# Retimed weight-tile measure/convert schedule and final-norm steps around the query/key projection loop

A Trainium2 kernel in raw Bass, reviewed for correctness before it was run.

## The reference

~~~python
import jax, jax.numpy as jnp
from jax import lax
import numpy as np
import math
D_MODEL = 1024
BATCH = 1
SEQ = 1024
DEPTH = 1
D_MIX = D_MODEL
D_A = D_MIX // 2
D_B = D_MIX - D_A
CHUNK = 128
H_A = 4
HD_A = D_A // H_A
H_B = 4
HD_B = D_B // H_B
CONV_W = 31
D_FF = 4 * D_MODEL
IN_COLS = 2 * D_A + 2 * D_B
EPS = 1e-6
def rms_norm(x, g):
    xf = x.astype(jnp.float32)
    y = xf * lax.rsqrt(jnp.mean(xf * xf, axis=-1, keepdims=True) + EPS)
    return (y * g.astype(jnp.float32)).astype(x.dtype)
def layer_norm(x, g, b):
    xf = x.astype(jnp.float32)
    mu = jnp.mean(xf, axis=-1, keepdims=True)
    var = jnp.mean(jnp.square(xf - mu), axis=-1, keepdims=True)
    y = (xf - mu) * lax.rsqrt(var + EPS)
    return (y * g.astype(jnp.float32) + b.astype(jnp.float32)).astype(x.dtype)
def spatial_gating(u_a, v_a, ln_g, ln_b, w_s, b_s):
    bsz, seq, _ = u_a.shape
    u = jax.nn.gelu(u_a, approximate=False)
    v = layer_norm(jax.nn.gelu(v_a, approximate=False), ln_g, ln_b)
    v = v.reshape(bsz, seq // CHUNK, CHUNK, H_A, HD_A)
    mask = jnp.tril(jnp.ones((CHUNK, CHUNK), dtype=w_s.dtype))
    w = w_s * mask[None]
    mixed = jnp.einsum('hts,bcshd->bcthd', w, v)
    mixed = mixed + jnp.transpose(b_s)[None, None, :, :, None]
    return u * mixed.reshape(bsz, seq, D_A)
def conformer_conv(val_b, gate_b, conv_w, conv_b, ln_g, ln_b):
    bsz, seq, _ = val_b.shape
    g = val_b * jax.nn.sigmoid(gate_b)
    c = lax.conv_general_dilated(
        g, conv_w[:, None, :].astype(g.dtype),
        window_strides=(1,), padding=[(CONV_W - 1, 0)],
        dimension_numbers=('NWC', 'WIO', 'NWC'),
        feature_group_count=D_B)
    c = c + conv_b
    c = layer_norm(c.reshape(bsz, seq, H_B, HD_B),
                   ln_g.reshape(H_B, HD_B), ln_b.reshape(H_B, HD_B))
    return jax.nn.silu(c).reshape(bsz, seq, D_B)
def first_inputs(seed: int = 0) -> dict:
    key = jax.random.key(seed)
    ks = jax.random.split(key, 20)
    f32 = jnp.float32
    nrm = lambda k, shape, scale: jax.random.normal(k, shape, f32) * scale
    return {
        "x": jax.random.normal(ks[0], (BATCH, SEQ, D_MODEL), f32),
        "norm1_g": 1.0 + nrm(ks[1], (DEPTH, D_MODEL), 0.05),
        "w_in": nrm(ks[2], (DEPTH, D_MODEL, IN_COLS), D_MODEL ** -0.5),
        "sgu_ln_g": 1.0 + nrm(ks[3], (DEPTH, D_A), 0.05),
        "sgu_ln_b": nrm(ks[4], (DEPTH, D_A), 0.02),
        "sgu_w": nrm(ks[5], (DEPTH, H_A, CHUNK, CHUNK), CHUNK ** -0.5),
        "sgu_b": 1.0 + nrm(ks[6], (DEPTH, H_A, CHUNK), 0.1),
        "conv_w": nrm(ks[7], (DEPTH, CONV_W, D_B), CONV_W ** -0.5),
        "conv_b": nrm(ks[8], (DEPTH, D_B), 0.02),
        "conv_ln_g": 1.0 + nrm(ks[9], (DEPTH, D_B), 0.05),
        "conv_ln_b": nrm(ks[10], (DEPTH, D_B), 0.02),
        "w_out": nrm(ks[11], (DEPTH, D_MIX, D_MODEL), D_MIX ** -0.5),
        "norm2_g": 1.0 + nrm(ks[12], (DEPTH, D_MODEL), 0.05),
        "w_ff1": nrm(ks[13], (DEPTH, D_MODEL, D_FF), D_MODEL ** -0.5),
        "w_ff2": nrm(ks[14], (DEPTH, D_FF, D_MODEL), D_FF ** -0.5),
        "final_g": 1.0 + nrm(ks[15], (D_MODEL,), 0.05),
    }
def first_block(x, norm1_g, w_in, sgu_ln_g, sgu_ln_b, sgu_w, sgu_b, conv_w, conv_b,
              conv_ln_g, conv_ln_b, w_out, norm2_g, w_ff1, w_ff2, final_g):
    for l in range(DEPTH):
        h = rms_norm(x, norm1_g[l])
        proj = jnp.einsum('bsd,dc->bsc', h, w_in[l])
        u_a = proj[..., :D_A]
        v_a = proj[..., D_A:2 * D_A]
        val_b = proj[..., 2 * D_A:2 * D_A + D_B]
        gate_b = proj[..., 2 * D_A + D_B:]
        a_out = spatial_gating(u_a, v_a, sgu_ln_g[l], sgu_ln_b[l], sgu_w[l], sgu_b[l])
        b_out = conformer_conv(val_b, gate_b, conv_w[l], conv_b[l],
                               conv_ln_g[l], conv_ln_b[l])
        mix = jnp.concatenate([a_out, b_out], axis=-1)
        x = x + jnp.einsum('bsc,cd->bsd', mix, w_out[l])
        h = rms_norm(x, norm2_g[l])
        f = jnp.square(jax.nn.relu(jnp.einsum('bsd,df->bsf', h, w_ff1[l])))
        x = x + jnp.einsum('bsf,fd->bsd', f, w_ff2[l])
    return rms_norm(x, final_g)
DEPTH_2 = 2
N_A_LAYERS = DEPTH_2 // 2
N_B_LAYERS = DEPTH_2 - N_A_LAYERS
QB = 128
DA_HEAD_DIM = 64
DA_HEADS = D_MODEL // (2 * DA_HEAD_DIM)
DA_QK = DA_HEADS * 2 * DA_HEAD_DIM
DA_V = DA_HEADS * 2 * DA_HEAD_DIM
DA_IN = 2 * DA_QK + DA_V + DA_V
LAMBDA_INIT = tuple(0.8 - 0.6 * math.exp(-0.3 * l) for l in range(N_A_LAYERS))
SB_HEAD_DIM = 64
SB_HEADS = D_MODEL // SB_HEAD_DIM
SB_W = SB_HEADS * SB_HEAD_DIM
SB_IN = SB_W + SB_W
ROPE_THETA = 500000.0
ROT_DIM = DA_HEAD_DIM // 4
RMS_EPS = 1e-6
def _rms(x, g):
    xf = x.astype(jnp.float32)
    y = xf * lax.rsqrt(jnp.mean(xf * xf, axis=-1, keepdims=True) + RMS_EPS)
    return (y * g.astype(jnp.float32)).astype(x.dtype)
def _rope_partial(t, pos):
    half = ROT_DIM // 2
    inv = jnp.power(jnp.float32(ROPE_THETA), -jnp.arange(half, dtype=jnp.float32) / half)
    ang = pos.astype(jnp.float32)[:, None] * inv[None, :]
    cos = jnp.cos(ang)[None, :, None, :]
    sin = jnp.sin(ang)[None, :, None, :]
    t1 = t[..., :half].astype(jnp.float32)
    t2 = t[..., half:ROT_DIM].astype(jnp.float32)
    rot = jnp.concatenate([t1 * cos - t2 * sin, t1 * sin + t2 * cos], axis=-1)
    return jnp.concatenate([rot.astype(t.dtype), t[..., ROT_DIM:]], axis=-1)
def _to_blocks(t):
    b, s, h, d = t.shape
    return t.reshape(b, s // QB, QB, h, d).transpose(1, 0, 3, 2, 4)
def _from_blocks(o):
    nb, b, h, qb, e = o.shape
    return o.transpose(1, 0, 3, 2, 4).reshape(b, nb * qb, h, e)
def _diff_attention(q1, q2, k1, k2, v, lam):
    s_len = q1.shape[1]
    kpos = jnp.arange(s_len)
    scale = DA_HEAD_DIM ** -0.5
    def block(args):
        i, qb1, qb2 = args
        qpos = i * QB + jnp.arange(QB)
        mask = kpos[None, :] <= qpos[:, None]
        def probs(qb, k):
            s = jnp.einsum('bhqd,bshd->bhqs', qb, k).astype(jnp.float32) * scale
            return jax.nn.softmax(jnp.where(mask, s, -jnp.inf), axis=-1)
        a = probs(qb1, k1) - lam * probs(qb2, k2)
        return jnp.einsum('bhqs,bshe->bhqe', a.astype(v.dtype), v)
    nb = s_len // QB
    o = lax.map(block, (jnp.arange(nb), _to_blocks(q1), _to_blocks(q2)))
    return _from_blocks(o)
def _stick_breaking(q, k, v):
    s_len = q.shape[1]
    kpos = jnp.arange(s_len)
    scale = SB_HEAD_DIM ** -0.5
    def block(args):
        i, qb = args
        qpos = i * QB + jnp.arange(QB)
        mask = kpos[None, :] < qpos[:, None]
        z = jnp.einsum('bhqd,bshd->bhqs', qb, k).astype(jnp.float32) * scale
        log_beta = jax.nn.log_sigmoid(z)
        log_1mb = jnp.where(mask, jax.nn.log_sigmoid(-z), 0.0)
        suffix = lax.cumsum(log_1mb, axis=3, reverse=True) - log_1mb
        a = jnp.where(mask, jnp.exp(log_beta + suffix), 0.0)
        return jnp.einsum('bhqs,bshe->bhqe', a.astype(v.dtype), v)
    nb = s_len // QB
    o = lax.map(block, (jnp.arange(nb), _to_blocks(q)))
    return _from_blocks(o)
def _diff_layer(x, pos, norm_g, w_in, w_out, q_norm, k_norm, lq1, lk1, lq2, lk2,
                subln, lambda_init):
    b, s, _ = x.shape
    h = _rms(x, norm_g)
    proj = h @ w_in
    q, k, v, g = jnp.split(proj, [DA_QK, 2 * DA_QK, 2 * DA_QK + DA_V], axis=-1)
    q = q.reshape(b, s, DA_HEADS, 2, DA_HEAD_DIM)
    k = k.reshape(b, s, DA_HEADS, 2, DA_HEAD_DIM)
    v = v.reshape(b, s, DA_HEADS, 2 * DA_HEAD_DIM)
    qs = [_rope_partial(_rms(q[:, :, :, c], q_norm), pos) for c in range(2)]
    ks = [_rope_partial(_rms(k[:, :, :, c], k_norm), pos) for c in range(2)]
    lam = (jnp.exp(jnp.sum(lq1.astype(jnp.float32) * lk1.astype(jnp.float32)))
           - jnp.exp(jnp.sum(lq2.astype(jnp.float32) * lk2.astype(jnp.float32)))
           + lambda_init)
    o = _diff_attention(qs[0], qs[1], ks[0], ks[1], v, lam)
    o = _rms(o, subln) * (1.0 - lambda_init)
    o = o.reshape(b, s, DA_V) * jax.nn.silu(g)
    return x + o @ w_out
def _shared_kv(x, kv_norm, w_kv):
    b, s, _ = x.shape
    kv = _rms(x, kv_norm) @ w_kv
    k, v = jnp.split(kv, [SB_W], axis=-1)
    return (k.reshape(b, s, SB_HEADS, SB_HEAD_DIM), v.reshape(b, s, SB_HEADS, SB_HEAD_DIM))
def _sb_layer(x, k, v, norm_g, w_in, w_out):
    b, s, _ = x.shape
    proj = _rms(x, norm_g) @ w_in
    q, g = jnp.split(proj, [SB_W], axis=-1)
    o = _stick_breaking(q.reshape(b, s, SB_HEADS, SB_HEAD_DIM), k, v)
    o = o.reshape(b, s, SB_W) * jax.nn.silu(g)
    return x + o @ w_out
def second_inputs(seed: int = 0) -> dict:
    key = jax.random.key(seed)
    ks = jax.random.split(key, 20)
    f32 = jnp.float32
    nrm = lambda k, shape, scale: jax.random.normal(k, shape, f32) * scale
    gain = lambda k, shape: 1.0 + 0.02 * jax.random.normal(k, shape, f32)
    return {
        "x": jax.random.normal(ks[0], (BATCH, SEQ, D_MODEL), f32),
        "a_norm": gain(ks[1], (N_A_LAYERS, D_MODEL)),
        "a_w_in": nrm(ks[2], (N_A_LAYERS, D_MODEL, DA_IN), D_MODEL ** -0.5),
        "a_w_out": nrm(ks[3], (N_A_LAYERS, DA_V, D_MODEL), DA_V ** -0.5),
        "a_q_norm": gain(ks[4], (N_A_LAYERS, DA_HEAD_DIM)),
        "a_k_norm": gain(ks[5], (N_A_LAYERS, DA_HEAD_DIM)),
        "a_lq1": nrm(ks[6], (N_A_LAYERS, DA_HEAD_DIM), 0.1),
        "a_lk1": nrm(ks[7], (N_A_LAYERS, DA_HEAD_DIM), 0.1),
        "a_lq2": nrm(ks[8], (N_A_LAYERS, DA_HEAD_DIM), 0.1),
        "a_lk2": nrm(ks[9], (N_A_LAYERS, DA_HEAD_DIM), 0.1),
        "a_subln": gain(ks[10], (N_A_LAYERS, 2 * DA_HEAD_DIM)),
        "kv_norm": gain(ks[11], (D_MODEL,)),
        "w_kv": nrm(ks[12], (D_MODEL, 2 * SB_W), D_MODEL ** -0.5),
        "b_norm": gain(ks[13], (N_B_LAYERS, D_MODEL)),
        "b_w_in": nrm(ks[14], (N_B_LAYERS, D_MODEL, SB_IN), D_MODEL ** -0.5),
        "b_w_out": nrm(ks[15], (N_B_LAYERS, SB_W, D_MODEL), SB_W ** -0.5),
    }
def second_block(x, a_norm, a_w_in, a_w_out, a_q_norm, a_k_norm, a_lq1, a_lk1, a_lq2,
              a_lk2, a_subln, kv_norm, w_kv, b_norm, b_w_in, b_w_out):
    pos = jnp.arange(x.shape[1])
    shared_k = None
    shared_v = None
    for layer in range(DEPTH_2):
        if layer < N_A_LAYERS:
            x = _diff_layer(x, pos, a_norm[layer], a_w_in[layer], a_w_out[layer],
                            a_q_norm[layer], a_k_norm[layer], a_lq1[layer], a_lk1[layer],
                            a_lq2[layer], a_lk2[layer], a_subln[layer], LAMBDA_INIT[layer])
        else:
            if layer == N_A_LAYERS:
                shared_k, shared_v = _shared_kv(x, kv_norm, w_kv)
            j = layer - N_A_LAYERS
            x = _sb_layer(x, shared_k, shared_v, b_norm[j], b_w_in[j], b_w_out[j])
    return x
def setup_inputs(seed=0):
    out = dict(first_inputs(seed))
    for name, value in second_inputs(seed + 1).items():
        if name != "x":
            out[name + "_2"] = value
    return out
def reference(
    x, norm1_g, w_in, sgu_ln_g, sgu_ln_b, sgu_w, sgu_b, conv_w, conv_b, conv_ln_g, conv_ln_b,
    w_out, norm2_g, w_ff1, w_ff2, final_g, a_norm_2, a_w_in_2, a_w_out_2, a_q_norm_2,
    a_k_norm_2, a_lq1_2, a_lk1_2, a_lq2_2, a_lk2_2, a_subln_2, kv_norm_2, w_kv_2, b_norm_2,
    b_w_in_2, b_w_out_2,
):
    x = first_block(
        x, norm1_g, w_in, sgu_ln_g, sgu_ln_b, sgu_w, sgu_b, conv_w, conv_b, conv_ln_g,
        conv_ln_b, w_out, norm2_g, w_ff1, w_ff2, final_g,
    )
    return second_block(
        x, a_norm_2, a_w_in_2, a_w_out_2, a_q_norm_2, a_k_norm_2, a_lq1_2, a_lk1_2, a_lq2_2,
        a_lk2_2, a_subln_2, kv_norm_2, w_kv_2, b_norm_2, b_w_in_2, b_w_out_2,
    )
_drawn_inputs = setup_inputs
def setup_inputs(seed=0):
    import zlib
    import numpy as np
    out = dict(_drawn_inputs(seed))
    spreads = {}
    factors = {'sgu_ln_g': 3.856,
     'sgu_ln_b': 8.0,
     'conv_ln_b': 4.939,
     'a_norm_2': 4.021,
     'a_q_norm_2': 8.0,
     'a_k_norm_2': 8.0,
     'a_lq1_2': 7.542,
     'a_lk1_2': 5.4,
     'a_lk2_2': 4.772,
     'a_subln_2': 6.245,
     'kv_norm_2': 7.005,
     'b_norm_2': 7.102}
    for name, (base, spread) in spreads.items():
        noise = np.random.default_rng([zlib.crc32(name.encode()), seed]).standard_normal(out[name].shape)
        drawn = base * np.exp(spread * noise) if base else spread * noise
        out[name] = __import__('jax').numpy.asarray(drawn.astype(out[name].dtype))
    for name, factor in factors.items():
        out[name] = (out[name] * factor).astype(out[name].dtype)
    return out
~~~

## The kernel before

This version passed the check below.

Parts that the change does not touch are left out, as marked.

~~~python
import math
from contextlib import ExitStack
import concourse.bass as bass
from concourse import mybir
F32 = mybir.dt.float32
F16 = mybir.dt.float16
BF16 = mybir.dt.bfloat16
I32 = mybir.dt.int32
ALU = mybir.AluOpType
ACT = mybir.ActivationFunctionType
AX = mybir.AxisListType
P = 128
S = 1024
D = 1024
NT = S // P
EPS = 1e-6
TAPS = 31
PAD = TAPS - 1
LAM0 = 0.8 - 0.6
NEG = -1.0e36
TINY = 1.0e-30
EXPONENT = 0x7F800000
ROWS = {"norm1": 0, "norm2": 8, "final_g": 16, "a_norm_2": 24, "kv_norm_2": 32, "b_norm_2": 40,
        "conv_b": 48, "conv_ln_g": 52, "conv_ln_b": 56}
LINE = {"sgu_ln_g": (0, 512), "sgu_ln_b": (512, 512), "a_q_norm_2": (1024, 64), "a_k_norm_2": (1088, 64),
        "a_lq1_2": (1152, 64), "a_lk1_2": (1216, 64), "a_lq2_2": (1280, 64), "a_lk2_2": (1344, 64),
        "a_subln_2": (1408, 128)}
NORM = {"norm1": 0, "norm2": 1, "a_norm_2": 3, "kv_norm_2": 4, "b_norm_2": 5}
# ... lines 29 to 56 left out
    def activation(self, *a, **k):
        return self.engine.activation(*a, **k) if self.engine else Nothing()
    def copy(self, *a):
        return self.engine.copy(*a) if self.engine else Nothing()
    def memset(self, *a):
        return self.engine.memset(*a) if self.engine else Nothing()
    def tensor_copy(self, *a):
        return self.engine.tensor_copy(*a) if self.engine else Nothing()
    def tensor_tensor(self, *a):
        return self.engine.tensor_tensor(*a) if self.engine else Nothing()
    def tensor_scalar(self, *a):
        return self.engine.tensor_scalar(*a) if self.engine else Nothing()
    def scalar_tensor_tensor(self, out, in0, scalar, in1, op0, op1):
        if not self.engine:
            return Nothing()
        return self.engine.scalar_tensor_tensor(out=out, in0=in0, scalar=scalar, in1=in1, op0=op0, op1=op1)
    def tensor_tensor_reduce(self, *a):
        return self.engine.tensor_tensor_reduce(*a) if self.engine else Nothing()
    def tensor_tensor_scan(self, *a):
        return self.engine.tensor_tensor_scan(*a) if self.engine else Nothing()
    def tensor_reduce(self, *a, **k):
        return self.engine.tensor_reduce(*a, **k) if self.engine else Nothing()
    def reciprocal(self, *a):
        return self.engine.reciprocal(*a) if self.engine else Nothing()
    def bn_stats(self, *a):
        return self.engine.bn_stats(*a) if self.engine else Nothing()
    def bn_aggr(self, *a):
        return self.engine.bn_aggr(*a) if self.engine else Nothing()
    def partition_all_reduce(self, *a):
        return self.engine.partition_all_reduce(*a) if self.engine else Nothing()
class Banks:
    def __init__(self, ps):
        self.aps = [ps[:, 512 * i:512 * i + 512] for i in range(8)]
        self.turn, self.place, self.held, self.before, self.emptied = 0, {}, {}, {}, {}
        self.among = range(8)
    def again(self):
        self.turn, self.held = 0, {}
    def take(self, key):
        i = self.among[self.turn % len(self.among)]
        self.turn += 1
        return self.take_at(key, i)
    def take_at(self, key, i):
        self.place[key], self.before[key] = i, self.held.get(i)
        self.held[i] = key
        return self.aps[i]
    def ap(self, key):
        return self.aps[self.place.get(key, 0)]
    def empty(self, keys, signal, *mark):
        up = signal.up(*mark)
        for key in keys:
            self.emptied[key] = signal.last()
        return up
    def free(self, key):
        return self.emptied.get(self.before[key], (None, 0))
TILES = [("w_in", 1024, 0), ("w_in", 1536, 0), ("w_in", 512, 0), ("w_in", 0, 0), ("w_out", 0, 0),
         ("w_out", 512, 0), ("w_ff1", 0, 0), ("w_ff1", 512, 0)]
for _c in range(2, 8):
    TILES += [("w_ff2", None, 512 * (_c - 2)), ("w_ff1", 512 * _c, 0)]
TILES += [("w_ff2", None, 3072), ("w_ff2", None, 3584)]
TILES += [("a_w_in_2", 512 * _c, 0) for _c in range(8)] + [("a_w_out_2", 0, 0), ("a_w_out_2", 512, 0)]
TILES += [("w_kv_2", 512 * _c, 0) for _c in range(4)] + [("b_w_in_2", 512 * _c, 0) for _c in range(4)]
TILES += [("b_w_out_2", 0, 0), ("b_w_out_2", 512, 0)]
UP = [6, 7, 9, 11, 13, 15, 17, 19]
DOWN = [8, 10, 12, 14, 16, 18, 20, 21]
MEASURE, CONVERT = {}, {}
for _i in range(7, 38):
    if _i not in (28, 29):
        MEASURE[_i, 1], CONVERT[_i, 2] = _i + 2, _i + 2
for _i in (7, 8, 19, 20, 21, 22, 23, 24, 25, 26, 30, 31, 32, 33, 35):
    del MEASURE[_i, 1], CONVERT[_i, 2]
for _j, _m, _c in ((7, None, (6, 7)), (8, (7, 2), (7, 3)), (9, (7, 6), (7, 7)), (10, (8, 6), (8, 8)),
                   (21, (19, 1), (19, 2)), (22, (19, 6), (20, 1)), (23, (20, 7), (21, 13)),
                   (24, (22, 6), (23, 5)), (25, (24, 2), (24, 4)), (26, (24, 7), (25, 1)),
                   (27, (25, 4), (25, 6)), (28, (26, 2), (26, 4)), (32, (30, 7), (30, 8)),
                   (33, (31, 4), (32, 4)), (34, (32, 8), (33, 1)), (35, (33, 5), (33, 6)),
                   (37, (35, 3), (35, 8))):
    CONVERT[_c] = _j
    if _m:
        MEASURE[_m] = _j
LOW = {(_i, _at + 1): _j for (_i, _at), _j in CONVERT.items() if (_i, _at) != (35, 8) and (_i, _at) != (30, 8)}
LOW[36, 1], LOW[31, 1] = 37, 32
BOUNDED = (24, 25, 26, 27, 30)
def block_kernel(nc, A):
    ctx = ExitStack()
    with ctx:
        def sb(name, shape, dt=F32):
            return ctx.enter_context(nc.sbuf_tensor(name, shape, dt))
        signals = {}
        def sig(name):
            if name not in signals:
                signals[name] = Signal(ctx.enter_context(nc.semaphore("s_" + name)))
            return signals[name]
        R0 = sb("R0", [P, 8192])
        R1 = sb("R1", [P, 8192])
        R2 = sb("R2", [P, 8192])
        R3 = sb("R3", [P, 4096 + 4 * (S + PAD)])
        RG = sb("RG", [P, 16384])
        WS = RG[:, 8192:16384]
        ident = sb("ident", [P, P])
        ones = sb("ones", [P, P])
        OV = sb("OV", [P, 2304])
        lng, lnb = OV[:, 0:512], OV[:, 512:1024]
        sguK = OV[:, 1024:1536].rearrange("p (h t) -> p h t", h=4)
        bias = R3[0:3, 1792:2304]
        bias_part = OV[0:3, 1792:2048].bitcast(BF16)
        bias_parts = OV[0:3, 1536:1792].bitcast(BF16)
        cent = OV[:, 2048:2176]
        taps = OV[:, 2176:2300]
        sqb = OV[:, 1024:1536]
        rp = OV[:, 1536:1792].rearrange("p (a n) -> p a n", a=2)
        rope = OV[:, 1792:2048].rearrange("p (t f) -> p t f", t=NT)
        identb = sb("identb", [P, P], BF16)
        maskb = sb("maskb", [P, P], BF16)
        cols = sb("cols", [P, 60])
        PB = sb("PB", [P, 256])
        qg, kg, subln = PB[:, 0:64], PB[:, 64:128], PB[:, 128:256]
        lamt = sb("lamt", [P, 8])
        st = sb("st", [P, 64])
        rs = sb("rs", [P, 64])
        dg = sb("dg", [P, 4, P])
        mx = sb("mx", [P, 32])
        ls = OV[:, 1792:1920]
        oss2 = sb("oss2", [P, 64])
        scl = sb("scl", [P, 128])
        oss = sb("oss", [P, 16])
        orr = sb("orr", [P, 16])
        epst = sb("epst", [P, 1])
        PS = ctx.enter_context(nc.psum_tensor("PS", [P, 4096], F32))
        banks = Banks(PS)
        xs = nc.dram_tensor("xspill", [P, 8192], F32, kind="Internal").ap()
        xs2 = nc.dram_tensor("xspill2", [P, 8192], F32, kind="Internal").ap()
        HINV = scl[:, 0:6]
        ssc = scl[:, 14:15]
        ksc, zsc, nsc, vsc = (scl[:, 6 + 2 * i:8 + 2 * i] for i in range(4))
        def col(i, n=1):
            return scl[:, i:i + n]
        def w_col(i, j):
            return col(72 + 3 * (i % 4) + j)
        def w_inv(i):
            return col(48 + i % 3)
        def w_scale(i, j=0):
            return col(51 + 2 * (i % 3) + j)
# ... lines 199 to 219 left out
        HT = R0[:, :].bitcast(F16).rearrange("p (t s k q) -> p t s k q", t=8, s=2, k=8)
# ... lines 221 to 243 left out
        XS = R3[:, 4096:8192].rearrange("p (t d) -> p t d", t=4)
        XT = view_kt(R1)
        G = R3[:, 4096:4096 + 4 * (S + PAD)].rearrange("p (m t) -> p m t", m=4)
        SQ1 = R3[:, 0:4096].rearrange("p (k n) -> p k n", k=8)
        MIX = view_kt(R2)
        V = R3[:, 0:4096].rearrange("p (t d) -> p t d", t=8)
# ... lines 250 to 252 left out
        SQC = R0[:, 0:4096].rearrange("p (m n) -> p m n", m=4)
# ... lines 254 to 256 left out
        MH = [a.bitcast(F16).rearrange("p (s k n) -> p s k n", s=2, k=4) for a in (R3[:, 0:4096], R2[:, 0:4096])]
        SQ3 = R3[:, 4096:8192].rearrange("p (k n) -> p k n", k=8)
        DGM = [OV[:, 512 * n:512 * n + 512].rearrange("p (t q) -> p t q", t=4) for n in range(2)]
        SQ2 = R2[:, 0:4096].rearrange("p (k n) -> p k n", k=8)
        SQ2n = R2[:, 4096:8192].rearrange("p (k n) -> p k n", k=8)
        FT = R2[:, 0:4096].rearrange("p (k n) -> p k n", k=4)
        FH = [R3[:, 4096 * i:4096 * i + 4096].bitcast(F16).rearrange("p (s k n) -> p s k n", s=2, k=4)
              for i in range(2)]
        SQF = [SQ2n, SQ1]
# ... lines 266 to 271 left out
        QT = R2[:, :].bitcast(F16).rearrange("p (t s k q) -> p t s k q", t=8, s=2, k=8)
        KTt = R3[:, 0:8192].bitcast(F16).rearrange("p (s k n) -> p s k n", s=2, k=8)
        VV = view_kt(R1)
        def qkb(u):
            return (R3[:, 4096:6144] if u < 16 else R1[:, 0:2048])[:, 512 * (u % 4):512 * (u % 4) + 512]
        GG = R0[:, :].rearrange("p (t d) -> p t d", t=8)
        EA = [WS[:, 1024 * i:1024 * i + 1024] for i in range(4)]
        E2 = [WS[:, 4096 + 1024 * i:5120 + 1024 * i] for i in range(3)]
        AT = [OV[:, 0:1024], WS[:, 7168:8192]]
# ... lines 281 to 284 left out
        EB = [WS[:, 1024 * i:1024 * i + 1024] for i in range(4)]
        EC = [WS[:, 4096 + 1024 * i:5120 + 1024 * i] for i in range(3)]
        AT2 = [OV[:, 1024 * i:1024 * i + 1024] for i in range(2)]
        XB3 = view_kt(R1)
        OUT = [R3[:, 1024 * i:1024 * i + 1024] for i in range(8)]
# ... lines 290 to 340 left out
        def tensor(e):
# ... lines 342 to 521 left out
                    mm.then_inc(*full.up(*key))
                    last_product[i] = key
            centre(0)
            centre(1)
            centre_sums(0)
            convolve(range(4))
            for z, (n, c, mi) in enumerate(out_order):
                if z == 1:
                    centre_sums(1)
                if z == 3:
                    centre_spread(0)
                if z == 4:
                    centre_spread(1)
                if z == 6:
                    centre(2)
                if z == 8:
                    centre_sums(2)
                if z == 11:
                    centre_spread(2)
                out_part(0, n, c, mi)
                if z < 6:
                    convolve(range(4 + 2 * z, 6 + 2 * z))
            for z, (n, c, mi) in enumerate(out_order[:4]):
                if z == 2:
                    centre(3)
                out_part(1, n, c, mi, range(3))
            centre_sums(3)
            centre_spread(3)
            banks.among = range(8)
            for z, (n, c, mi) in enumerate(out_order):
                if z == 10:
                    sums("norm2", 0)
                if z == 11:
                    spread("norm2", 0)
                out_part(1, n, c, mi, range(3, 4) if z < 4 else range(4))
            def up(c):
                for z, (mi, n) in enumerate(half_first):
                    if c == 0 and z == 1:
                        sums("norm2", 1)
                    if c == 0 and z == 2:
                        spread("norm2", 1)
                    product_t(UP[c], mi, n, h_rhs, ("up", c, mi, n), ready=h_ready("norm2", n))
            def down(key):
                _, c, mi, n = key
                e.wait_ge(*sig("f_low").at(c, n))
                product_t(DOWN[c], mi, n, lambda k, n, s: FH[c % 2][:, s, k, cols512(n)], key)
            up(0)
            up(1)
            for c in range(2, 8):
                for key in ff_middle[c]:
                    down(key)
                up(c)
            for key in ff_end[0] + ff_end[1]:
                down(key)
            for j, key in enumerate(ff_end[2]):
                if j == 6:
                    sums("final", 0)
                if j == 8:
                    spread("a_norm_2", 0)
                down(key)
            def qk_turn(u):
                b = banks.take(("qt", u))
                e.wait_ge(*sig("rotated").at(u))
                e.wait_ge(*banks.free(("qt", u)))
                for h in range(4):
                    mm = e.transpose(b[:, 128 * h:128 * h + 128], qkb(u)[:, 128 * h:128 * h + 128], ident[:, :])
                mm.then_inc(*full.up("qt", u))
            for u, (which, c, t) in enumerate(qk_units):
                if u == 2:
                    sums("final", 1)
                if u == 3:
                    spread("a_norm_2", 1)
                if u in (6, 10):
                    spread("final_g", u // 10)
                feed(22 + 2 * which + c, t + 1)
                product_n(22 + 2 * which + c, t, ("qk", u), ready=h_ready("a_norm_2", t // 4))
                if u > 2:
                    qk_turn(u - 3)
            for c in range(2):
                for t in range(NT):
                    product_n(26 + c, t, ("vv", c, t))
                    if c == 0 and t < 3:
                        qk_turn(29 + t)
            for t in range(NT):
                if t == 2:
                    bound(30)
                for c in range(2):
                    product_n(28 + c, t, ("gg", t, c))
            def finish_turn(i, g, bank=None):
                b = banks.take(("ot", i, g)) if bank is None else banks.take_at(("ot", i, g), bank)
                e.wait_ge(*sig("o_gated_pool").at(i) if i < 4 or i == 7 else sig("o_gated_dve").at(i))
                e.wait_ge(*banks.free(("ot", i, g)))
                for k in range(4):
                    at = 512 * g + 128 * k
                    mm = e.transpose(b[:, 128 * k:128 * k + 128], GG[:, i, at:at + 128], ident[:, :])
                mm.then_inc(*full.up("ot", i, g))
            e.wait_ge(*sig("constants").at("identity"))
            e.wait_ge(*sig("bank_dve").at("qt", 31))
            def scores(u):
                i, hs = da_groups[u]
                w = width(i)
                for c in range(2):
                    for q in range(0, da_width(u), 512):
                        banks.take_at(("za", u, c, q), da_bank(u, c) + q // 512)
                        e.wait_ge(*banks.free(("za", u, c, q)))
                for x, h in enumerate(hs):
                    z = [da_scores(u, c)[:, w * x:w * x + w] for c in range(2)]
                    for q in range(0, w, 512):
                        n = min(512, w - q)
                        for a, b in ((0, 0), (0, 1), (1, 0)):
                            for c in range(2):
                                pr = slice(64 * c, 64 * c + 64)
                                e.matmul(z[c][:, q:q + n], QT[pr, i, a, h, :], KTt[pr, b, h, q:q + n],
                                         start=(a + b == 0), stop=(a == 1))
                    mm = [e.matmul(z[c][:, w - 128:w], identb[:, :], maskb[:, :], start=False, stop=True,
                                   skip_group_check=True) for c in range(2)]
                for c in range(2):
                    mm[c].then_inc(*full.up("za", u, c))
            def turn_a(v, part):
                if 0 <= v < N and part < len(halves(da_width(v))):
                    s, at, n = halves(da_width(v))[part]
                    b = banks.take_at(("ta", v, s), 6)
                    e.wait_ge(*sig("joined_a").at(v))
                    e.wait_ge(*banks.free(("ta", v, s)))
                    for x in range(0, n, 128):
                        mm = e.transpose(b[:, x:x + 128], EA[v % 4][:, at + x:at + x + 128], ident[:, :])
                    mm.then_inc(*full.up("ta", v, s))
            N = len(da_groups)
            for u in range(N + 3):
                if u < N:
                    scores(u)
                turn_a(u - 2, 0)
                if u >= 3:
                    v = u - 3
                    i, hs = da_groups[v]
                    for x, h in enumerate(hs):
                        if h % 4 == 0:
                            banks.take_at(("pva", i, h // 4), 7)
                            e.wait_ge(*banks.free(("pva", i, h // 4)))
                            e.wait_ge(*sig("bank_act").at("vv", 1, NT - 1))
                        bo = banks.ap(("pva", i, h // 4))
# ... lines 663 to 744 left out
            N = len(sb_groups)
# ... lines 746 to 793 left out
        def vector(e):
# ... lines 795 to 1199 left out
            def final_factors(n):
# ... lines 1201 to 1207 left out
                                ALU.mult).then_inc(*banks.empty([("sums", "final", n)], sig("bank_dve"), "final", n))
                e.wait_ge(*sig("final_root2").at(n))
                e.reciprocal(rs[:, 8 + c:12 + c], st[:, 8 + c:12 + c]).then_inc(*step.up())
                e.wait_ge(*step.last())
                e.tensor_tensor(rs[:, 8 + c:12 + c], rs[:, 8 + c:12 + c], rs[:, c:c + 4], ALU.mult).then_inc(*step.up())
            def final_h(n, ks):
                normalize("a_norm_2", n, XT, lambda k: SQF[n][:, k, :], ks)
            def final_x(n, ks):
                e.wait_ge(*full.at("spread", "final_g", n))
                b = banks.ap(("spread", "final_g", n))
                for k in ks:
                    x = XT[:, k, cols512(n)]
                    up_ = banks.empty([("spread", "final_g", n)], sig("final_x"), n, k) if k == 7 else sig("final_x").up(n, k)
                    e.scalar_tensor_tensor(tokens4(x), tokens4(x), gain("final_g", k), tokens4(b), ALU.mult,
                                           ALU.mult).then_inc(*up_)
            up(0)
            split_f(0)
            up(1)
            e.wait_ge(*full.at("spread", "norm2", 1))
            e.tensor_tensor(cols[:, 24:32], cols[:, 24:32], cols[:, 16:24], ALU.mult).then_inc(*sig("final_gains").up())
            for c in range(2, 8):
                for j, key in enumerate(ff_middle[c]):
                    if j == 1:
                        split_f(c - 1)
                    down(key, j + 1)
                up(c)
            for j, key in enumerate(ff_end[0]):
                if j == 1:
                    split_f(7)
                down(key, j + 1)
            for j, key in enumerate(ff_end[1]):
                down(key, j + 1)
            for j, key in enumerate(ff_end[2]):
                if j == 6:
                    final_factors(0)
                    diagonal(("norm2", 1), ("a_norm_2", 0), 8)
                if 8 <= j < 12:
                    final_h(0, range(2 * j - 16, 2 * j - 14))
                down(key, j % 8 + 9)
            g3 = lambda a: a.rearrange("p (g d) -> p g d", g=8)
            def qk_norm(u):
                which, c, t = qk_units[u]
                i, q = 22 + 2 * which + c, qkb(u)
                key = ("qk", u)
                gn = (qg, kg)[which].rearrange("p (o d) -> p o d", o=1).broadcast_to([P, 8, 64])
                if t == 0:
                    h_scale(i, "a_norm_2")
                e.wait_ge(*sig("w_scale").at(i, 0))
                e.wait_ge(*sig("qk_square").at(u))
                e.tensor_reduce(oss[:, 0:8], g3(sqb), AX.X, ALU.add).then_inc(*sig("qk_sum").up(u))
                if u >= 4:
                    e.wait_ge(*full.at("qt", u - 4))
                if u >= 16:
                    e.wait_ge(*sig("spilled").at())
                e.scalar_tensor_tensor(g3(q), g3(banks.ap(key)), w_scale(i), gn, ALU.mult, ALU.mult).then_inc(
                    *banks.empty([key], sig("qk_gain"), u))
                e.wait_ge(*sig("qk_gain").at(u))
                e.wait_ge(*sig("qk_root").at(u))
                e.reciprocal(orr[:, 8:16], orr[:, 0:8]).then_inc(*step.up())
                e.wait_ge(*step.last())
                e.tensor_tensor(g3(q), g3(q), orr[:, 8:16].rearrange("p (g o) -> p g o", o=1).broadcast_to([P, 8, 64]),
                                ALU.mult).then_inc(*sig("qk_scaled").up(u))
            def qk_low(u):
                key = ("qt", u)
                e.wait_ge(*sig("qk_high").at(u))
                e.tensor_tensor(qk_dst(u, 1), banks.ap(key).rearrange("p (h q) -> p h q", h=4), qk_dst(u, 0),
                                ALU.subtract).then_inc(*banks.empty([key], sig("bank_dve"), *key))
            for u in range(32):
                if u == 2:
                    final_factors(1)
                    diagonal(("a_norm_2", 0), ("a_norm_2", 1), 12)
                if u == 4:
                    diagonal(("a_norm_2", 1), ("final_g", 0), 0)
                if 3 <= u < 7:
                    final_h(1, range(2 * u - 6, 2 * u - 4))
                if u in (7, 8):
                    final_x(0, range(4 * u - 28, 4 * u - 24))
                if u == 8:
                    diagonal(("final_g", 0), ("final_g", 1), 4)
                if u in (10, 11):
                    final_x(1, range(4 * u - 40, 4 * u - 36))
                qk_norm(u)
                if u > 2:
                    qk_low(u - 3)
                which, c, t = qk_units[u]
                feed(22 + 2 * which + c, t + 1)
            for c in range(2):
                for t in range(NT):
                    feed(26 + c, t + 1)
                    if c == 0 and t < 3:
                        qk_low(29 + t)
                    if t == 0:
                        h_scale(26 + c, "a_norm_2")
            for t in range(NT):
                if t == 0:
                    h_scale(28, "a_norm_2")
                    h_scale(29, "a_norm_2")
                    measure(30)
                if t == 2:
                    factor(30)
                if t == 3:
                    convert_low(30)
                e.wait_ge(*sig("gg_gain").at(t))
                e.tensor_reduce(col(32 + t), GG[:, t, :], AX.X, ALU.max, apply_absolute_value=True).then_inc(*step.up())
            e.wait_ge(*step.last())
            e.tensor_reduce(col(123), col(32, 8), AX.X, ALU.max).then_inc(*sig("o_peak").up())
            measure(31)
            def finish_tile(i):
                r3 = rs[:, 32 + 8 * (i % 4):40 + 8 * (i % 4)].rearrange("p (h o) -> p h o", o=1).broadcast_to([P, 8, P])
                o3 = GG[:, i, :].rearrange("p (h e) -> p h e", h=8)
                e.wait_ge(*sig("o_rs").at(i // 4))
                e.tensor_tensor(o3, o3, r3, ALU.mult).then_inc(*sig("o_gated_dve").up(i))
            def finish_start(bt4):
                l1, m = l_sum(0, 4 * bt4, 0, 32), oss2[:, 32 * bt4:32 * bt4 + 32]
                e.wait_ge(*sig("exp").at(da_first - 1 if bt4 == 0 else len(da_groups) - 1, 1))
                e.tensor_tensor(l1, l1, l1, ALU.mult).then_inc(*step.up())
                e.wait_ge(*step.last())
                e.wait_ge(*sig("o_sum").at(4 * bt4 + 3, 1))
                e.scalar_tensor_tensor(m, l1, EPS * P, m, ALU.mult, ALU.add).then_inc(*sig("o_mean").up(bt4))
                e.wait_ge(*sig("o_root").at(bt4))
                e.reciprocal(rs[:, 32:64], st[:, 32:64]).then_inc(*sig("o_rs").up(bt4))
            def finish_factor():
                e.wait_ge(*sig("o_top").at())
                e.tensor_scalar(col(124), col(124), math.sqrt(P), None, ALU.mult).then_inc(*step.up())
                e.wait_ge(*step.last())
                power(col(61), col(125), col(124)).then_inc(*sig("o_factor").up())
            def finish_low(i, g):
                key = ("ot", i, g)
                e.wait_ge(*sig("o_high").at(i, g))
                low_half(HT[:, i, 0, 4 * g:4 * g + 4, :], HT[:, i, 1, 4 * g:4 * g + 4, :],
                         banks.ap(key).rearrange("p (k q) -> p k q", k=4), col(125)).then_inc(
                    *banks.empty([key], sig("bank_dve"), *key))
            def top(u, sides):
                n, w = len(da_groups[u][1]), width(da_groups[u][0])
                c, m = sides[0], da_scale(u, sides[0])
                if len(sides) == 2:
                    b = 512 * da_bank(u, 0)
                    z = PS[:, b:b + 1024].rearrange("p (c k) -> p c k", c=2)[:, :, 0:n * w]
                    z = z.rearrange("p c (h k) -> p c h k", h=n)
                    m = mx[:, m:m + 2 * n]
                    out = m.rearrange("p (c h) -> p c h", c=2)
                else:
                    z, m = da_scores(u, c), mx[:, m:m + 1]
# ... lines 1351 to 1355 left out
            N = len(da_groups)
# ... lines 1357 to 1470 left out
            N = len(sb_groups)
# ... lines 1472 to 1523 left out
        def scalar(e):
# ... lines 1525 to 1750 left out
                        total(7)
            def split_f(c):
                e.wait_ge(*sig("ff_factor").at(c))
                e.wait_ge(*(full.at("down", c - 2, 7, 1) if c > 1 else full.at("out", 1, 1, 1, 3)))
                for n in range(2):
                    e.activation(FH[c % 2][:, 0, :, cols512(n)], FT[:, :, cols512(n)], ACT.Copy,
                                 scale=col(114 + c % 2)).then_inc(*sig("f_high").up(c, n))
            def final_roots(n):
                c = 4 * n
                e.wait_ge(*full.at("sums", "final", n))
                e.activation(st[:, c:c + 4], banks.ap(("sums", "final", n))[:, 0:4], ACT.Sqrt, bias=epst[:, 0:1],
                             scale=1.0 / D).then_inc(*sig("final_root").up(n))
                e.wait_ge(*sig("bank_dve").at("final", n))
                e.activation(st[:, 8 + c:12 + c], st[:, 16 + c:20 + c], ACT.Sqrt, bias=epst[:, 0:1],
                             scale=1.0 / D).then_inc(*sig("final_root2").up(n))
            def final_h(n, ks):
                normalize("a_norm_2", n, lambda k: SQF[n][:, k, :], ks, full.at("up", 7, 3, 1))
            up(0)
            split_f(0)
            up(1)
            for c in range(2, 8):
                for j, key in enumerate(ff_middle[c]):
                    if j == 1:
                        split_f(c - 1)
                    feed(DOWN[c - 2], j + 1)
                up(c)
            for j, key in enumerate(ff_end[0]):
                if j == 1:
                    split_f(7)
                feed(DOWN[6], j + 1)
            e.wait_ge(*sig("final_gains").at())
            for j, key in enumerate(ff_end[1]):
                feed(DOWN[7], j + 1)
                square("final", 0, j, XT, sig("bank_dve").at(*key))
            for j, key in enumerate(ff_end[2]):
                if j == 6:
                    final_roots(0)
                if 8 <= j < 12:
                    final_h(0, range(2 * j - 16, 2 * j - 14))
                feed(DOWN[key[1]], j % 8 + 9)
                if j >= 8:
                    square("final", 1, j - 8, XT, sig("bank_dve").at(*key))
            e.wait_ge(*full.at("spread", "mix", 1, 3))
            e.wait_ge(*sig("v_norm").at(NT - 1))
            e.dma_start(rope, A["c_rope"].rearrange("(t p) f -> p t f", p=P)).then_inc(*sig("rope_in").up(by=16))
            def qk_square(u):
                which, c, t = qk_units[u]
                i, key = 22 + 2 * which + c, ("qk", u)
                e.wait_ge(*full.at(*key))
                e.wait_ge(*sig("w_scale").at(i, 0))
                if u:
                    e.wait_ge(*sig("qk_sum").at(u - 1))
                e.activation(sqb, banks.ap(key), ACT.Square, scale=w_scale(i)).then_inc(*sig("qk_square").up(u))
                e.wait_ge(*sig("qk_sum").at(u))
                e.activation(orr[:, 0:8], oss[:, 0:8], ACT.Sqrt, bias=epst[:, 0:1], scale=1.0 / 64).then_inc(
                    *sig("qk_root").up(u))
            def qk_high(u):
                e.wait_ge(*full.at("qt", u))
                which, c, t = qk_units[u]
                if which:
                    e.wait_ge(*sig("h_low").at("a_norm_2", 1, 7))
                e.copy(qk_dst(u, 0), banks.ap(("qt", u)).rearrange("p (h q) -> p h q", h=4)).then_inc(
                    *sig("qk_high").up(u))
            def spill():
                e.wait_ge(*sig("final_x").at(0, 7))
                e.wait_ge(*sig("final_x").at(1, 7))
                e.dma_start(xs, R1[:, :]).then_inc(*sig("spilled").up(by=16))
            for u in range(32):
                if u == 2:
                    final_roots(1)
                if 3 <= u < 7:
                    final_h(1, range(2 * u - 6, 2 * u - 4))
                if u == 12:
                    spill()
                qk_square(u)
                if u > 2:
                    qk_high(u - 3)
                which, c, t = qk_units[u]
                feed(22 + 2 * which + c, t + 1)
            for c in range(2):
                for t in range(NT):
                    feed(26 + c, t + 1)
                    if c == 0 and t < 3:
                        qk_high(29 + t)
                    e.wait_ge(*sig("spilled").at())
                    e.wait_ge(*full.at("vv", c, t))
                    e.wait_ge(*sig("w_scale").at(26 + c, 0))
                    e.activation(VV[:, t, cols512(c)], banks.ap(("vv", c, t)), ACT.Copy, scale=w_scale(26 + c)).then_inc(
                        *banks.empty([("vv", c, t)], sig("bank_act"), "vv", c, t))
            for t in range(NT):
                if t == 3:
                    convert(30)
                for c in range(2):
                    key = ("gg", t, c)
                    e.wait_ge(*full.at("gg", t, 1))
                    e.wait_ge(*sig("w_scale").at(28 + c, 0))
                    e.activation(GG[:, t, cols512(c)], banks.ap(key), ACT.Silu, scale=w_scale(28 + c)).then_inc(
                        *banks.empty([key], sig("bank_act"), *key))
            def finish_high(i, g):
                key = ("ot", i, g)
                e.wait_ge(*sig("o_factor").at())
                e.wait_ge(*full.at("ot", i, 1))
                e.activation(HT[:, i, 0, 4 * g:4 * g + 4, :], banks.ap(key).rearrange("p (k q) -> p k q", k=4),
                             ACT.Copy, scale=col(125)).then_inc(*sig("o_high").up(i, g))
            def finish_root(bt4):
                e.wait_ge(*sig("o_mean").at(bt4))
                if bt4:
                    e.wait_ge(*sig("o_rs").at(0))
                e.activation(st[:, 32:64], oss2[:, 32 * bt4:32 * bt4 + 32], ACT.Sqrt, scale=1.0 / P).then_inc(*sig("o_root").up(bt4))
            def turned(v, part):
                if 0 <= v < N and part < len(halves(da_width(v))):
                    s, at, n = halves(da_width(v))[part]
                    e.wait_ge(*full.at("ta", v, s))
                    if v >= 2:
                        i, hs = da_groups[v - 2]
                        e.wait_ge(*full.at("pva", i, hs[-1]))
                    e.copy(AT[v % 2][:, at:at + n], banks.ap(("ta", v, s))[:, 0:n]).then_inc(
                        *banks.empty([("ta", v, s)], sig("turned_a"), v, s))
            def exp(u, c):
                i, hs = da_groups[u]
                w = width(i)
                out = EA[u % 4] if c == 0 else E2[u % 3]
                e.wait_ge(*sig("top_a").at(u, c) if u >= da_first else sig("top_a").at(u, 1))
                if c == 0 and u >= 4:
                    e.wait_ge(*full.at("ta", u - 4, halves(da_width(u - 4))[-1][0]))
                if c == 1 and u >= 3:
                    e.wait_ge(*sig("joined_a").at(u - 3))
                held = [("za", u, c, q) for q in range(0, da_width(u), 512)]
                for x, h in enumerate(hs):
                    j = da_scale(u, c, x)
                    ex = e.activation(out[:, w * x:w * x + w], da_scores(u, c)[:, w * x:w * x + w], ACT.Exp,
                                      bias=mx[:, j:j + 1], scale=ssc, accum_out=l_sum(c, i, h))
                ex.then_inc(*banks.empty(held, sig("exp"), u, c))
            N = len(da_groups)
            for u in range(N + 4):
                if u < N:
                    exp(u, 0)
                turned(u - 2, 1)
                if u < N:
                    exp(u, 1)
# ... lines 1891 to 1974 left out
            N = len(sb_groups)
# ... lines 1976 to 2188 left out
_INS = ["x", "norm1_g", "w_in", "sgu_ln_g", "sgu_ln_b", "sgu_w", "sgu_b", "conv_w", "conv_b", "conv_ln_g",
# ... lines 2190 to 2209 left out
def kernel(**inputs):
# ... lines 2211 to 2218 left out
    for name, a in given.items():
        arrays[f"in_{name}"] = a
        args[name] = nc.dram_tensor(f"in_{name}", a.shape, _mybir.dt.from_np(a.dtype), kind="ExternalInput").ap()
    args["out"] = nc.dram_tensor("out_dram", (1, S, D), F32, kind="ExternalOutput").ap()
# ... lines 2223 to 2226 left out
~~~

## The change

The change evens out the work that accompanies the q/k/v/gate projections. Tiles 24 to 27 are each converted at the second feed of the preceding tile, and tiles 28 and 29 are converted later. The second half of the final normalisation starts one unit later, so TensorE does not stall on its sums, and its h tiles are finished in three units instead of four. The spread and diagonal steps of the output gain move to match.

~~~diff
--- before.py
+++ after.py
@@ -121,14 +121,14 @@
 MEASURE, CONVERT = {}, {}
 for _i in range(7, 38):
     if _i not in (28, 29):
         MEASURE[_i, 1], CONVERT[_i, 2] = _i + 2, _i + 2
-for _i in (7, 8, 19, 20, 21, 22, 23, 24, 25, 26, 30, 31, 32, 33, 35):
+for _i in (7, 8, 19, 20, 21, 22, 23, 24, 25, 26, 27, 30, 31, 32, 33, 35):
     del MEASURE[_i, 1], CONVERT[_i, 2]
 for _j, _m, _c in ((7, None, (6, 7)), (8, (7, 2), (7, 3)), (9, (7, 6), (7, 7)), (10, (8, 6), (8, 8)),
                    (21, (19, 1), (19, 2)), (22, (19, 6), (20, 1)), (23, (20, 7), (21, 13)),
-                   (24, (22, 6), (23, 5)), (25, (24, 2), (24, 4)), (26, (24, 7), (25, 1)),
-                   (27, (25, 4), (25, 6)), (28, (26, 2), (26, 4)), (32, (30, 7), (30, 8)),
+                   (24, (22, 5), (23, 2)), (25, (23, 7), (24, 2)), (26, (24, 7), (25, 2)),
+                   (27, (25, 7), (26, 2)), (28, (26, 6), (26, 7)), (29, (27, 4), (27, 5)), (32, (30, 7), (30, 8)),
                    (33, (31, 4), (32, 4)), (34, (32, 8), (33, 1)), (35, (33, 5), (33, 6)),
                    (37, (35, 3), (35, 8))):
     CONVERT[_c] = _j
     if _m:
@@ -586,13 +586,13 @@
                 for h in range(4):
                     mm = e.transpose(b[:, 128 * h:128 * h + 128], qkb(u)[:, 128 * h:128 * h + 128], ident[:, :])
                 mm.then_inc(*full.up("qt", u))
             for u, (which, c, t) in enumerate(qk_units):
-                if u == 2:
+                if u == 3:
                     sums("final", 1)
-                if u == 3:
+                if u == 4:
                     spread("a_norm_2", 1)
-                if u in (6, 10):
+                if u in (7, 10):
                     spread("final_g", u // 10)
                 feed(22 + 2 * which + c, t + 1)
                 product_n(22 + 2 * which + c, t, ("qk", u), ready=h_ready("a_norm_2", t // 4))
                 if u > 2:
@@ -1272,15 +1272,16 @@
                 e.wait_ge(*sig("qk_high").at(u))
                 e.tensor_tensor(qk_dst(u, 1), banks.ap(key).rearrange("p (h q) -> p h q", h=4), qk_dst(u, 0),
                                 ALU.subtract).then_inc(*banks.empty([key], sig("bank_dve"), *key))
             for u in range(32):
-                if u == 2:
+                if u == 3:
                     final_factors(1)
                     diagonal(("a_norm_2", 0), ("a_norm_2", 1), 12)
-                if u == 4:
+                    final_h(1, range(4))
+                if u in (4, 5):
+                    final_h(1, range(2 * u - 4, 2 * u - 2))
+                if u == 5:
                     diagonal(("a_norm_2", 1), ("final_g", 0), 0)
-                if 3 <= u < 7:
-                    final_h(1, range(2 * u - 6, 2 * u - 4))
                 if u in (7, 8):
                     final_x(0, range(4 * u - 28, 4 * u - 24))
                 if u == 8:
                     diagonal(("final_g", 0), ("final_g", 1), 4)
@@ -1815,12 +1816,13 @@
                 e.wait_ge(*sig("final_x").at(0, 7))
                 e.wait_ge(*sig("final_x").at(1, 7))
                 e.dma_start(xs, R1[:, :]).then_inc(*sig("spilled").up(by=16))
             for u in range(32):
-                if u == 2:
+                if u == 3:
                     final_roots(1)
-                if 3 <= u < 7:
-                    final_h(1, range(2 * u - 6, 2 * u - 4))
+                    final_h(1, range(4))
+                if u in (4, 5):
+                    final_h(1, range(2 * u - 4, 2 * u - 2))
                 if u == 12:
                     spill()
                 qk_square(u)
                 if u > 2:
~~~

## The check

The check is the build for the chip, then a run in the instruction-level simulator with its race detector on. The run must end, and the outputs must be finite and agree with the reference within bounds. The ways it can end:

A. it passes
B. a data race: two accesses to the same memory (SBUF, PSUM or DRAM) that nothing orders, a PSUM bank conflict among them
C. a semaphore race: a wait that different increments can meet, or an increment or clear that is not ordered with a wait and can change what the wait sees
D. deadlock or hang: instructions wait on each other for ever, whether the build finds the cycle, the simulator stops, or the run times out
E. NaN or inf turns up in an output or on the way
F. wrong values: finite, but they differ from the reference by more than the check allows
G. a read of memory that was never written or still holds another tile's data, or an access out of bounds
H. the build refuses the kernel: no space, an operand or instruction that the hardware rules do not allow, or a check of the builder such as low-precision accumulation
I. the chip stops the program with an error

## The review, before the run

The kernel is raw Bass with hand-made semaphores. A reordering inside one engine's stream therefore shows up mainly as a cycle of waits.

**Final-norm shift.**
- TensorE now issues `sums("final", 1)` at u=3 and `spread("a_norm_2", 1)` at u=4.
- VectorE and ScalarE call `final_h(1, range(4))` at u=3, so they wait on a spread that follows product 3 and `qk_turn(0)`. Those need only unit 0's rotation, n=0 activations and the diagonal written before `final_h`. There is no cycle.
- `2*u-4` gives k=4,5 at u=4 and k=6,7 at u=5, so all eight k are covered once on both engines.
- The diagonal for `final_g` 0 moves to u=5, after the spread that reads the old one. `7//10` is 0 and `10//10` is 1, so the spread keys are unchanged. `final_x(0)` at u=7 waits for a spread issued at u=7 before product 7, which is fine.

**Banks.** The moved takes only permute the round robin. The spread at u=4 lands on the bank of a late `down` key, which is already emptied. Its own release at vector u=5 comes before the bank returns.

**Tables.** Removing 27 from the defaults and adding `(29, (27, 4), (27, 5))` leaves one entry per tile. The `LOW` keys become (23,3), (24,3), (25,3), (26,3), (26,8) and (27,6), with no clash. Scale columns go by i%3, and the tile three back is finished in each case.

**Order of measure and convert for tile 24.** This is the least trusted place. The definition of `qk_units` is not shown, but the old code constrains it.
- The old VectorE loop ran `final_h(1, ...)` for k=6,7 at u=6, after `qk_norm(5)`.
- `qk_norm(u)` waits on `qk_square` of u, which waits on `full.at("qk", u)`. The product behind it uses `ready=h_ready("a_norm_2", t // 4)`.
- The old version ended, so units 0 to 5 must all have t<4.
- Tile 22 has only four such units, and tiles 24 and 25 are not converted yet. At least two units of tile 23 must therefore come before any t=4 unit.
- `h_scale` runs at `t == 0`, so t=0 is the first of them and t=1 is the natural second.
- The likely order is 22:t0–3, 23:t0–3, 22:t4–7, 23:t4–7, with tiles 24 and 25 in plain order. The early conversion of 23 at (21,13) agrees with this.

Under that order the old entry `(24, (22, 6), (23, 5))` measured at u=9 and converted at u=12. The new entry `(24, (22, 5), (23, 2))` measures at u=8 and converts at u=5, with the low half at (23,3), u=6.

The conversion needs the factor, and the factor needs the measure. The explicit tile-30 sequence shows this order: `measure(30)`, `factor(30)`, then `convert(30)`.
- ScalarE would stop in `feed(23, 2)` at u=5, waiting for tile 24's factor.
- VectorE would stop at u=6 at the latest, because `qk_norm(6)` needs `qk_square(6)` from ScalarE. If the factor or bound also sits at the convert key, VectorE or TensorE stops at u=5.
- The measure stands at vector u=8 and is never reached. Nothing outside the loop can break this cycle.

If the order were plain t=0..7 instead, unit 4 would need k=6,7 of n=1. VectorE makes those at u=5, after `qk_norm(4)`. That is also a cycle, and the old code would have had it too.

Tile 25 (u=14 to 17), tile 26 (22 to 25), tile 27 (30 to 33), tile 28 (26,6 to 26,7) and tile 29 (27,4 to 27,5) are all in the right order.

**Numerics and layout.** No operand, shape, dtype or scale changes. If the run ends, the values should be the old ones. The remaining doubt is an unusual `qk_units`, for example one in which tile 23's t=1 comes after tile 22's t=4.

Chances: A 0.13, B 0.03, C 0.01, D 0.79, E 0.01, F 0.01, G 0.01, H 0.01, I 0.00.
Forecast: D

## The result

The version deadlocked.

~~~text
DeadlockException: Deadlock detected!
simulate(): machine quiescent with 19 timeline(s) still parked — deadlock:
  core 0 I-11983: parked on SemWait { wait: SyncWait { sync_type: semaphore, id: 120, ant_name: Some("s_w_peak"), wait_mode: sem_ge_imm, wait_value: Some(18), wait_reg: None }, receive_overhead_ns: 12 }
  core 0 I-126: parked on SemWait { wait: SyncWait { sync_type: semaphore, id: 104, ant_name: Some("s_weight"), wait_mode: sem_ge_imm, wait_value: Some(26), wait_reg: None }, receive_overhead_ns: 0 }
  core 0 I-4118: parked on SemWait { wait: SyncWait { sync_type: semaphore, id: 169, ant_name: Some("s_qk_square"), wait_mode: sem_ge_imm, wait_value: Some(6), wait_reg: None }, receive_overhead_ns: 7 }
  core 0 I-4120: parked on DeviceAcquire { device: Engine { engine: DVE, component: WAIT_STAGE }, role: OTHER, parts: DeviceParts { mask: 65535, mode: 0 } }
  core 0 I-4122: parked on DeviceAcquire { device: Engine { engine: DVE, component: WAIT_STAGE }, role: OTHER, parts: DeviceParts { mask: 65535, mode: 0 } }
  core 0 I-6603: parked on SemWait { wait: SyncWait { sync_type: semaphore, id: 173, ant_name: Some("s_qk_scaled"), wait_mode: sem_ge_imm, wait_value: Some(6), wait_reg: None }, receive_overhead_ns: 8 }
  core 0 I-883: parked on SemWait { wait: SyncWait { sync_type: semaphore, id: 100, ant_name: Some("s_bank_full"), wait_mode: sem_ge_imm, wait_value: Some(339), wait_reg: None }, receive_overhead_ns: 8 }
  core 0 I-885: parked on DeviceAcquire { device: Engine { engine: Activation, component: WAIT_STAGE }, role: OTHER, parts: DeviceParts { mask: 65535, mode: 0 } }
  core 0 I-887: parked on DeviceAcquire { device: Engine { engine: Activation, component: WAIT_STAGE }, role: OTHER, parts: DeviceParts { mask: 65535, mode: 0 } }
  core 0 I-889: parked on DeviceAcquire { device: Engine { engine: Activation, component: WAIT_STAGE }, role: OTHER, parts: DeviceParts { mask: 65535, mode: 0 } }
  core 0 I-891: parked on DeviceAcquire { device: Engine { engine: Activation, component: WAIT_STAGE }, role: OTHER, parts: DeviceParts { mask: 65535, mode: 0 } }
  core 0 I-893: parked on DeviceAcquire { device: Engine { engine: Activation, component: WAIT_STAGE }, role: OTHER, parts: DeviceParts { mask: 65535, mode: 0 } }
  core 0 I-895: parked on DeviceAcquire { device: Engine { engine: Activation, component: WAIT_STAGE }, role: OTHER, parts: DeviceParts { mask: 65535, mode: 0 } }
  core 0 I-897: parked on DeviceAcquire { device: Engine { engine: Activation, component: WAIT_STAGE }, role: OTHER, parts: DeviceParts { mask: 65535, mode: 0 } }
[cut]
~~~

## The repair

A later version passed the same check. Against the failing version:

~~~diff
--- before.py
+++ after.py
@@ -120,19 +120,19 @@
 DOWN = [8, 10, 12, 14, 16, 18, 20, 21]
 MEASURE, CONVERT = {}, {}
 for _i in range(7, 38):
     if _i not in (28, 29):
         MEASURE[_i, 1], CONVERT[_i, 2] = _i + 2, _i + 2
 for _i in (7, 8, 19, 20, 21, 22, 23, 24, 25, 26, 27, 30, 31, 32, 33, 35):
     del MEASURE[_i, 1], CONVERT[_i, 2]
 for _j, _m, _c in ((7, None, (6, 7)), (8, (7, 2), (7, 3)), (9, (7, 6), (7, 7)), (10, (8, 6), (8, 8)),
                    (21, (19, 1), (19, 2)), (22, (19, 6), (20, 1)), (23, (20, 7), (21, 13)),
-                   (24, (22, 5), (23, 2)), (25, (23, 7), (24, 2)), (26, (24, 7), (25, 2)),
+                   (24, (23, 3), (22, 6)), (25, (23, 7), (24, 2)), (26, (24, 7), (25, 2)),
                    (27, (25, 7), (26, 2)), (28, (26, 6), (26, 7)), (29, (27, 4), (27, 5)), (32, (30, 7), (30, 8)),
                    (33, (31, 4), (32, 4)), (34, (32, 8), (33, 1)), (35, (33, 5), (33, 6)),
                    (37, (35, 3), (35, 8))):
     CONVERT[_c] = _j
     if _m:
         MEASURE[_m] = _j
 LOW = {(_i, _at + 1): _j for (_i, _at), _j in CONVERT.items() if (_i, _at) != (35, 8) and (_i, _at) != (30, 8)}
 LOW[36, 1], LOW[31, 1] = 37, 32
 BOUNDED = (24, 25, 26, 27, 30)
@@ -593,18 +593,19 @@
                     spread("a_norm_2", 1)
                 if u in (7, 10):
                     spread("final_g", u // 10)
                 feed(22 + 2 * which + c, t + 1)
                 product_n(22 + 2 * which + c, t, ("qk", u), ready=h_ready("a_norm_2", t // 4))
                 if u > 2:
                     qk_turn(u - 3)
             for c in range(2):
                 for t in range(NT):
+                    feed(26 + c, t + 1)
                     product_n(26 + c, t, ("vv", c, t))
                     if c == 0 and t < 3:
                         qk_turn(29 + t)
             for t in range(NT):
                 if t == 2:
                     bound(30)
                 for c in range(2):
                     product_n(28 + c, t, ("gg", t, c))
             def finish_turn(i, g, bank=None):
~~~

## Which parts matter

Each of these was run through the same check:

- only the part of the repair at lines 129 to 129 (from `(24, (22, 5), (23, 2)), (25, (23, 7), (24, 2)), (26, (24, 7), (25, 2))`) of the failing version: failed with a data race ("PsumBankConflict: PSUM bank conflict (core 0): PE WRITE(PS) and the earlier DVE READ(PS) both use PSUM bank 0, partitions 0-31, and nothing orders them: the earlier instruction is DVE instruction #1029 and engine PE is only synchronized with DVE instructions through #1019. Two engines may not access one 2048-byte PSUM bank within the same 32-partition quadrant at the same time, reads included and whether or not their bytes overlap (here partitions 0-127 on DVE and 0-127 on PE): the bank is one single-ported RAM per partition and the hardware does not arb")
- only the part of the repair at lines 602 to 602 (from `product_n(26 + c, t, ("vv", c, t))`) of the failing version: deadlocked, as before

## Why

**The fault.** One table entry placed the conversion of weight tile 24 before its measurement:

`(24, (22, 5), (23, 2))`

The first pair is the `feed` key of the measurement, the second that of the conversion. The lines that set the order of the units, `qk_units`, are left out. The old version can end only if two units of tile 23 come before tile 22's fifth feed, and the repaired entry measures before it converts only if tile 23's third feed comes before tile 22's sixth. The order that fits is tile 22 t=0..3, tile 23 t=0..3, tile 22 t=4..7, tile 23 t=4..7. Then `feed(23, 2)` is in trip u=5 and `feed(22, 5)` in trip u=8. The old entry ran from u=9 to u=12; the new one runs backwards, from u=8 to u=5.

**The cycle, in code order.**
- TensorE, u=5: `feed(22 + 2 * which + c, t + 1)` stands before `product_n(...)`. Tile 24 is in `BOUNDED`. Its bound needs the peak that the measurement gives.
- ScalarE, u=5: `qk_square(5)` begins with `e.wait_ge(*full.at(*key))`, the product of that same trip.
- VectorE, u=5: `qk_norm(5)` waits for `sig("qk_square").at(u)`. Its `feed` with the measurement is three trips later.

TensorE therefore waits for VectorE's measurement at u=8. VectorE waits at u=5 for ScalarE, and ScalarE waits at u=5 for TensorE.

The message fits. `s_qk_square` is raised once per unit, so the wait for 6 is unit 5. `s_qk_scaled` for 6 is the result of `qk_norm(5)`. `s_bank_full` and `s_w_peak` are the other two links. The dump names no engine for the `s_w_peak` wait, so TensorE as its holder is an inference, and `feed` and `bound` are left out. The `s_weight` wait is not explained here.

**The repair.** The new entry, `(24, (23, 3), (22, 6))`, measures in u=6 and converts in u=9, so the measurement is ahead again. That cures the deadlock. With this line alone the run did not deadlock and failed in another way. With only the other line it deadlocked as before.

**A second fault behind it.** The line-129 run ended in a `PsumBankConflict` between a PE write and a DVE read of bank 0. The change moved tile 27's conversion from `(25, 6)`, inside the query/key loop, to `(26, 2)`, inside the `vv` loop. VectorE and ScalarE call `feed(26 + c, t + 1)` there; TensorE did not. Tile 27 is in `BOUNDED`, so TensorE's share at that key was, as far as the printed code shows, never issued.

`Banks.ap` returns `self.aps[self.place.get(key, 0)]`, bank 0 for a key that was never taken. A VectorE read of the missing bound would land in bank 0 with no order against TensorE. This last step is an inference that matches the message. Adding `feed(26 + c, t + 1)` to TensorE's `vv` loop supplies the missing work. It is a cure, and both lines are needed to pass.

**Not involved.** The shift of `sums`, `spread`, `diagonal` and `final_h` stands unchanged in the version that passed. So do the entries for tiles 25 to 29, which play no part in the deadlock, though tile 27's is half of the second fault.

## On a chip

The cycle is in the kernel's own semaphore waits, so a chip would hang as well: the Trainium skill, "Debugging Trainium Hangs", lists an unsatisfiable set of waits as a cause of kernel hangs, and the run would time out. The second fault could also do harm once the deadlock is gone: the page "PSUM — Partial Sum Buffer" says that two engines on one bank and quadrant at once raise `PSUM_COLLISION`, and that colliding reads mostly get wrong data.

## The review in hindsight

The forecast was right. The deciding step was to derive the unit order from the fact that the old version ended, and then to place the two keys: "measures at u=8 and converts at u=5". The run of the line-129 part bears this out.

The first account of where engines stop, "ScalarE would stop in `feed(23, 2)` at u=5", does not fit the dump. The wait on `s_qk_square` for 6 means ScalarE had not finished `qk_square(5)`, which stands before that `feed`. The review's own alternative, a bound at the convert key that stops TensorE at u=5, is the one that fits.

There is one real miss. The line "tile 27 (30 to 33), … all in the right order" compares the two places in time only. It assumes that every engine with work at a key calls `feed` there. TensorE's printed `vv` loop has `product_n(26 + c, t, ("vv", c, t))` and no `feed`, while `BOUNDED` contains 27. Comparing the engines' `vv` loops would have shown the second fault, which the deadlock hid.

## What to carry to other kernels

When a table of trip keys drives several engines, turn each key into its real trip number, since interleaved units can make a lower index come later, and check that every producer's key precedes its consumer's. Then check for each moved key that every engine with work at it has the call in that loop. A lookup with a default, such as a bank of 0 for an unknown key, can turn a missing producer into an access to a foreign bank. After a deadlock is cured, review the code beyond it afresh, because the run never reached it.
